# A change to a kernel

A Trainium2 kernel in raw Bass. Each change is traced through the code before it is run; then its result is given, and at the end why.

## The inputs

From the reference program:

~~~python
D_MODEL = 1024
BATCH = 1
SEQ = 1024
DEPTH = 2
GRID_W = 64
CTX_LEN = 256
EPS = 1e-6
NEG_INF = -1e30
HEAD_DIM = 64
N_Q_HEADS = (D_MODEL // 2) // HEAD_DIM
N_KV_HEADS = N_Q_HEADS // 4
Q_GROUP = N_Q_HEADS // N_KV_HEADS
WINDOW = 128
BLOCK = 128
ROPE_BASE = 10000.0
ATT_WIDTH = N_Q_HEADS * HEAD_DIM
KV_WIDTH = N_KV_HEADS * HEAD_DIM
GM_WIDTH = D_MODEL // 2
GM_GROUPS = 8
GM_GROUP_DIM = GM_WIDTH // GM_GROUPS
CHUNK = 128
Q_END = ATT_WIDTH
KV_END = Q_END + 2 * KV_WIDTH
IN_WIDTH = KV_END + 2 * GM_WIDTH
MIX_WIDTH = ATT_WIDTH + GM_WIDTH
POOL_SIZES = (2, 4, 8, 16)
POOL_GROUPS = len(POOL_SIZES)
POOL_GROUP_DIM = D_MODEL // POOL_GROUPS
D_FF_DENSE = 256 * ((8 * D_MODEL // 3 + 255) // 256)
N_EXPERTS = 8
TOP_K = 2
D_FF_EXPERT = 7 * D_MODEL // 2
N_EVEN = (DEPTH + 1) // 2
N_ODD = DEPTH // 2
kernel_name = "hybrid_window_gmlp_pool_moe_dit"
_drawn_inputs = setup_inputs
def setup_inputs(seed: int = 0) -> dict:
    key = jax.random.key(seed)
    ks = jax.random.split(key, 24)
    D = D_MODEL
    f32 = jnp.float32
    nrm = lambda k, shp, s: jax.random.normal(k, shp, f32) * s
    return {
        "x": nrm(ks[0], (BATCH, SEQ, D), 1.0),
        "c": nrm(ks[1], (BATCH, D), 1.0),
        "ctx": nrm(ks[2], (BATCH, CTX_LEN, D), 1.0),
        "c_ctx": nrm(ks[3], (D,), 1.0),
        "w_ada": nrm(ks[4], (DEPTH, D, 6 * D), D ** -0.5),
        "b_ada": nrm(ks[5], (DEPTH, 6 * D), 0.02),
        "w_in": nrm(ks[6], (N_EVEN, D, IN_WIDTH), D ** -0.5),
        "attn_sink": nrm(ks[7], (N_EVEN, N_Q_HEADS), 1.0),
        "gm_gain": 1.0 + nrm(ks[8], (N_EVEN, GM_WIDTH), 0.1),
        "gm_w_s": nrm(ks[9], (N_EVEN, GM_GROUPS, CHUNK, CHUNK), CHUNK ** -0.5),
        "gm_b_s": 1.0 + nrm(ks[10], (N_EVEN, GM_GROUPS, CHUNK), 0.1),
        "w_out": nrm(ks[11], (N_EVEN, MIX_WIDTH, D), MIX_WIDTH ** -0.5),
        "ffn_w_gate": nrm(ks[12], (N_EVEN, D, D_FF_DENSE), D ** -0.5),
        "ffn_w_up": nrm(ks[13], (N_EVEN, D, D_FF_DENSE), D ** -0.5),
        "ffn_w_down": nrm(ks[14], (N_EVEN, D_FF_DENSE, D), D_FF_DENSE ** -0.5),
        "pool_w": nrm(ks[15], (N_ODD, POOL_GROUPS, POOL_GROUP_DIM, POOL_GROUP_DIM), POOL_GROUP_DIM ** -0.5),
        "pool_scale": 1.0 + nrm(ks[16], (N_ODD, D), 0.1),
        "router_w": nrm(ks[17], (N_ODD, D, N_EXPERTS), D ** -0.5),
        "moe_w_gate": nrm(ks[18], (N_ODD, N_EXPERTS, D, D_FF_EXPERT), D ** -0.5),
        "moe_w_up": nrm(ks[19], (N_ODD, N_EXPERTS, D, D_FF_EXPERT), D ** -0.5),
        "moe_w_down": nrm(ks[20], (N_ODD, N_EXPERTS, D_FF_EXPERT, D), D_FF_EXPERT ** -0.5),
        "final_gain": 1.0 + nrm(ks[21], (D,), 0.1),
    }
def setup_inputs(seed=0):
    import zlib
    import numpy as np
    out = dict(_drawn_inputs(seed))
    spreads = {}
    factors = {'attn_sink': 31.127}
    for name, (base, spread) in spreads.items():
        noise = np.random.default_rng([zlib.crc32(name.encode()), seed]).standard_normal(out[name].shape)
        drawn = base * np.exp(spread * noise) if base else spread * noise
        out[name] = __import__('jax').numpy.asarray(drawn.astype(out[name].dtype))
    for name, factor in factors.items():
        out[name] = (out[name] * factor).astype(out[name].dtype)
    return out
~~~

## The kernel

This version passes the check below. Parts that the changes do not touch are left out, as marked.

~~~python
from contextlib import ExitStack
import numpy as np
import concourse.bass as bass
from concourse import mybir
P = 128
D = 1024
SEQ = 1024
CTX_LEN = 256
DEPTH = 2
GRID_W = 64
EPS = 1e-6
NEG_INF = -1e30
# ... lines 13 to 31 left out
TC = CTX_LEN // P
CHUNK_FF = 256
FB = CHUNK_FF // P
TOKENS = 512
TILES_PASS = TOKENS // P
# ... lines 37 to 40 left out
WIDTHS = (128, 144, 160) + tuple(range(256, TOKENS + 1, ROUND))
MAX_PASSES = N_EXPERTS + (TOP_K * SEQ - N_EXPERTS) // TOKENS
# ... lines 43 to 45 left out
def constants():
# ... lines 47 to 63 left out
    tile = [slice(i * P, (i + 1) * P) for i in range(TX)]
# ... lines 65 to 71 left out
    out["half_starts"] = (np.arange(TOKENS // ROUND) * 2 * ROUND).astype(f)
# ... lines 73 to 80 left out
    def sem(name):
        used.append(nc.alloc_semaphore(f"{phase}_{name}"))
        return used[-1]
    ctx.callback(clear)
    return sem
def modulation_phase(nc, mod, dram, keep, first_load):
    F, R = mybir.dt.float32, mybir.dt.float32r
    ACT, ALU = mybir.ActivationFunctionType, mybir.AluOpType
    ctx = ExitStack()
    with ctx:
        def sb(n, s, d=F):
            return ctx.enter_context(nc.sbuf_tensor(f"mod_{n}", s, d))
# ... lines 93 to 97 left out
        sem = phase_semaphores(nc, ctx, "mod")
        WBUF = 3
        w_sb = [sb(f"w{i}", [P, KD, 512]) for i in range(WBUF)]
        b_sb = [sb(f"b{i}", [P, 512]) for i in range(WBUF)]
        x_sb = sb("x", [P, TX + TC, D])
        c_col = sb("c", [P, 2, KD])
        c_silu = keep["c_silu"]
        lhs_mixed = sb("lhs_mixed", [P, KD, P])
        wide = [sb(f"wide{i}", [P, 512]) for i in range(2)]
        square = sb("square", [P, D])
        sums = sb("sums", [P, TX + TC])
        eps = sb("eps", [P, 1])
# ... lines 110 to 115 stand in the diff
        small_ld, x_ld = sem("small_ld"), [sem(f"x_ld{i}") for i in range(3)]
        w_ld = [sem(f"w_ld{i}") for i in range(WBUF)]
        silu, lhs, wide_mm, wide_out, col_mm, col_out = (
# ... lines 119 to 124 stand in the diff
        @block.sync
        def _(sp):
            sp.dma_start(c_col[:, 0, :], mod["c"].rearrange("a (k p) -> p (a k)", p=P)).then_inc(small_ld, 16)
            sp.dma_start(c_col[:, 1, :], mod["c_ctx"].rearrange("(k p) -> p k", p=P)).then_inc(small_ld, 16)
            sp.dma_start(keep["ident"][:, :], dram["ident"]).then_inc(small_ld, 16)
            x_tiles = mod["x"].rearrange("a (t p) d -> p (a t) d", p=P)
            def load_w(n):
                s = slice(n * 512, (n + 1) * 512)
                sp.dma_start(w_sb[n % WBUF][:, :, :], mod["w_ada"][0, :, s].rearrange("(k p) f -> p k f", p=P))\
# ... lines 134 to 144 left out
        def _(pe):
# ... lines 146 to 157 left out
                if n >= 2:
                    pe.wait_ge(col_out, n - 1)
                for j in range(4):
                    last = pe.matmul(col_ps[n % 2][:, j, :], wide[n % 2][:, j * P:(j + 1) * P],
                                     keep["ident"][:, 0:65:64], start=True, stop=True)
                last.then_inc(col_mm, 1)
            def turn():
                i = 0
                for g, (first, tiles, _) in enumerate(GROUPS):
# ... lines 167 to 173 stand in the diff
                        last.then_inc(turned, 1)
                        i += 1
            pe.wait_ge(small_ld, 48)
            for n in range(CHUNKS):
                products(n)
                if n >= 1:
                    columns(n - 1)
            columns(CHUNKS - 1)
            turn()
        @block.scalar
        def _(act):
# ... lines 185 to 187 left out
            for g, (first, tiles, _) in enumerate(GROUPS):
                act.wait_ge(x_ld[g], 16)
                for t in range(first, first + tiles):
                    if t:
                        act.wait_ge(squared, t)
                    act.activation(square[:, :], x_sb[:, t, :], ACT.Square, accum_out=sums[:, t:t + 1]).then_inc(squared, 1)
                act.wait_ge(squared, first + tiles)
                act.activation(root[:, first:first + tiles], sums[:, first:first + tiles], ACT.Sqrt, scale=1.0 / D,
                               bias=eps[:, 0:1]).then_inc(rooted, 1)
            act.wait_ge(col_out, CHUNKS)
            i = 0
# ... lines 199 to 212 stand in the diff
        def _(dve):
            dve.memset(eps[:, :], EPS).then_inc(eps_ok, 1)
            dve.wait_ge(silu, 1)
            dve.tensor_copy(lhs_mixed[:, :, 0:P // 2], c_silu[:, 0, :].unsqueeze(2).to_broadcast([P, KD, P // 2]))
            dve.tensor_copy(lhs_mixed[:, :, P // 2:P], c_silu[:, 1, :].unsqueeze(2).to_broadcast([P, KD, P // 2]))\
               .then_inc(lhs, 1)
            def sums_of(n):
                dve.wait_ge(wide_mm, n + 1)
                if n >= 2:
                    dve.wait_ge(col_mm, n - 1)
                dve.tensor_tensor(wide[n % 2][:, :], wide_ps[n % 2][:, :], b_sb[n % WBUF][:, :], ALU.add).then_inc(wide_out, 1)
            def columns_of(n):
                dve.wait_ge(col_mm, n + 1)
                vec, half = n // 2, (n % 2) * 4
                dve.tensor_scalar(keep["attn_cols"][:, 1 - vec, half:half + 4], col_ps[n % 2][:, :, 0], float(vec), None, ALU.add)
                dve.tensor_scalar(keep["attn_cols"][:, 3 - vec, half:half + 4], col_ps[n % 2][:, :, 1], float(vec), None, ALU.add)\
# ... lines 229 to 233 left out
            def normalize(g):
                first, tiles, _ = GROUPS[g]
                dve.wait_ge(rooted, g + 1)
                dve.reciprocal(rstd[:, first:first + tiles], root[:, first:first + tiles]).then_inc(inverted, 1)
                dve.wait_ge(inverted, g + 1)
                for t in range(first, first + tiles):
                    dve.tensor_scalar(x_sb[:, t, :], x_sb[:, t, :], rstd[:, t:t + 1], None, ALU.mult).then_inc(normed, 1)
            chunk(0)
            chunk(1)
            normalize(0)
            for n in range(2, CHUNKS):
                chunk(n)
            normalize(1)
# ... lines 247 to 258 stand in the diff
    ACT, ALU = mybir.ActivationFunctionType, mybir.AluOpType
    ctx = ExitStack()
    with ctx:
        def sb(n, s, d=F):
            return ctx.enter_context(nc.sbuf_tensor(f"proj_{n}", s, d))
        def ps(n, s):
            bank = ctx.enter_context(nc.psum_tensor(f"proj_{n}_ps", [P, 512], F))
            if len(s) == 3:
                return bank[:, 0:s[1] * s[2]].rearrange("p (a b) -> p a b", a=s[1])
            return bank[:, 0:s[1]]
        sem = phase_semaphores(nc, ctx, "proj")
# ... lines 270 to 282 left out
        turn_ps = [ps(f"turn{i}", [P, 4, P]) for i in range(2)]
# ... lines 284 to 290 left out
        rounded, split, mm, turned, turned_out, ready, chain, squared = (
            sem(n) for n in ("rounded", "split", "mm", "turned", "turned_out", "ready", "chain", "squared"))
# ... lines 293 to 322 left out
        def _(pe):
            def turn(u):
# ... lines 325 to 330 left out
                for j in range(4):
                    last = pe.transpose(turn_ps[i % 2][:, j, :], roped[i % 2][:, j * P:(j + 1) * P].bitcast(F),
                                        keep["ident"][:, :])
                last.then_inc(turned, 1)
# ... lines 335 to 344 left out
            for u, (i, t) in enumerate(UNITS):
                pe.wait_ge(split, i + 1)
# ... lines 347 to 349 left out
                here = slice(t * P, (t + 1) * P)
                for k in range(KD):
                    wh, wl = w_hi[i % 2][:, k, :], w_lo[i % 2][:, k, :]
                    pe.matmul(bank[:, :], keep["x_hi"][:, k, here], wh, start=(k == 0), stop=False)
                    pe.matmul(bank[:, :], keep["x_hi"][:, k, here], wl, start=False, stop=False)
                    last = pe.matmul(bank[:, :], keep["x_lo"][:, k, here], wh, start=False, stop=(k == KD - 1))
# ... lines 356 to 362 left out
        def _(act):
            def round_piece(i):
# ... lines 365 to 370 left out
                act.activation(w_hi[i % 2][:, :, :], raw[i % 2][:, :, :], ACT.Copy).then_inc(rounded, 1)
            def copy_turned(u):
                i = turns.index(u)
                piece, t = PIECES[UNITS[u][0]], UNITS[u][1]
                act.wait_ge(turned, i + 1)
                if i == 0:
                    act.wait_ge(summed, SUMS)
                if piece == "kv" and t == 0:
                    act.wait_ge(vec_mm, PROJ_VECTORS)
                    act.activation(keep["vec_part"][:, :], vec_ps[0:VEC_ROWS, :], ACT.Copy).then_inc(vec_out, 1)
                if piece[0] == "q":
                    to = keep["q_parts"][:, 4 * int(piece[1]):4 * int(piece[1]) + 4, t * P:(t + 1) * P]
                    act.activation(to, turn_ps[i % 2][:, :, :], ACT.Copy, scale=float(HEAD) ** -0.5).then_inc(turned_out, 1)
                else:
                    act.activation(keep["k_parts"][:, :, t * P:(t + 1) * P], turn_ps[i % 2][:, :, :], ACT.Copy)\
# ... lines 386 to 408 left out
        def _(dve):
# ... lines 410 to 414 left out
            def rest(i):
                dve.wait_ge(rounded, i + 1)
                dve.tensor_tensor(w_lo[i % 2][:, :, :], raw[i % 2][:, :, :], w_hi[i % 2][:, :, :].bitcast(F), ALU.subtract)\
                   .then_inc(split, 1)
# ... lines 419 to 449 left out
            for u, (i, t) in enumerate(UNITS):
# ... lines 451 to 455 left out
                if who[u] != "dve":
                    continue
# ... lines 458 to 463 left out
                if n >= 2:
                    dve.wait_ge(turned, n - 1)
                if PIECES[i] != "kv":
                    rotate(u, t, 4)
                    whole = with_cos[:, :].rearrange("p (h f) -> p h f", h=4)
                    upper, lower = (roped[n % 2].rearrange("p (h s f) -> p h s f", h=4, s=2)[:, :, s, :] for s in range(2))
                    link(dve.tensor_copy(upper, whole))
                    dve.tensor_tensor(lower, whole, upper.bitcast(F), ALU.subtract).then_inc(ready, 1)
                    continue
# ... lines 473 to 477 left out
                whole = with_cos[:, 0:P].rearrange("p (h f) -> p h f", h=2)
                parts = roped[n % 2].rearrange("p (h s d f) -> p h s d f", h=2, s=2, d=2)
                for d in range(2):
                    last = dve.tensor_copy(parts[:, :, 0, d, :], whole)
                link(last)
                for d in range(2):
                    last = dve.tensor_tensor(parts[:, :, 1, d, :], whole, parts[:, :, 0, d, :].bitcast(F), ALU.subtract)
                last.then_inc(ready, 1)
        @block.gpsimd
        def _(pool):
# ... lines 488 to 490 left out
            for j in range(MOD_LOADS):
# ... lines 492 to 494 left out
                rows = slice(j % 2 * D // 2, (j % 2 + 1) * D // 2)
# ... lines 496 to 499 left out
def attention_phase(nc, sink, w_ada, b_ada, gm, dram, keep):
    F, R = mybir.dt.float32, mybir.dt.float32r
    ACT, ALU, AX = mybir.ActivationFunctionType, mybir.AluOpType, mybir.AxisListType
    ctx = ExitStack()
    with ctx:
        def sb(n, s, d=F):
            return ctx.enter_context(nc.sbuf_tensor(f"att_{n}", s, d))
        def ps(n, s):
            return ctx.enter_context(nc.psum_tensor(f"att_{n}_ps", s, F))
        sem = phase_semaphores(nc, ctx, "att")
# ... lines 510 to 513 left out
        def top_sb(n, s, d=F):
            return ctx.enter_context(nc.sbuf_tensor(f"att_{n}", s, d, side="right"))
# ... lines 516 to 531 left out
        turn_ps = ps("turn", [P, 1024])
        out_ps = [ps(f"out{i}", [P, 512]) for i in range(2)]
        ld, made, scored, chain, minus_ok, exp_ok = (sem(n) for n in ("ld", "made", "scored", "chain", "minus", "exp"))
        turned, copied, valued, scaled, inverse_ok, written = (
            sem(n) for n in ("turned", "copied", "valued", "scaled", "inverse_ok", "written"))
# ... lines 537 to 547 left out
        def _(sp):
            sp.dma_start(prob[0][:, 0:3 * P], dram["mask"]).then_inc(ld, 16)
            sp.dma_start(sinks[:, :], sink[0, :].partition_broadcast(P)).then_inc(ld, 16)
            def load_mod(j):
# ... lines 552 to 554 left out
                rows = slice(j % 2 * D // 2, (j % 2 + 1) * D // 2)
# ... lines 556 to 571 left out
            for b in range(W_OUT_BLOCKS):
                k = slice(b * W_OUT_ROWS, (b + 1) * W_OUT_ROWS)
# ... lines 574 to 577 left out
        def _(pe):
            def score(s):
# ... lines 580 to 592 left out
                blocks = slice(1 if first == n * P else 0, (last - first) // P, 2)
# ... lines 594 to 596 left out
            def turn(s):
# ... lines 598 to 602 left out
                for j in range((last - first + CTX) // P):
                    x = pe.transpose(turn_ps[:, FAR + j * P:FAR + (j + 1) * P], prob[s % PROBS][:, j * P:(j + 1) * P],
                                     keep["ident"][:, :])
                x.then_inc(turned, 1)
            def value(g, quarter):
# ... lines 608 to 610 left out
                cols = slice(side * HEAD, (side + 1) * HEAD)
# ... lines 612 to 615 left out
                tiles = [(j, TX + j) for j in range(TC)] + [(TC + j, first // P + j) for j in range((last - first) // P)]
                parts = [(odd, m) for odd in range(2) for m in range(len(tiles))]
                for odd, m in parts[quarter * len(parts) // 4:(quarter + 1) * len(parts) // 4]:
                    at, tile = tiles[m]
                    out = out_ps[g % 2][odd * HEAD:(odd + 1) * HEAD, 0:GROUP // 2 * P].rearrange("p (a q) -> p a q", q=P)
                    x = pe.matmul(out, keep["v"][:, tile, cols], prob_t[g % 2][:, at, odd:GROUP:2, :],
                                  start=(m == 0), stop=(m == len(tiles) - 1))
# ... lines 623 to 723 left out
        def _(act):
            act.wait_ge(ld, 32)
            act.activation(ident_r[:, :], keep["ident"][:, :], ACT.Copy).then_inc(made, 1)
            act.activation(mask_r[:, :], prob[0][:, 0:3 * P], ACT.Copy).then_inc(made, 1)
            act.wait_ge(v_made, 2)
            act.activation(v_root[:, :], v_sum[:, :], ACT.Sqrt, scale=1.0 / GM, bias=eps[:, 0:1]).then_inc(v_rooted, 1)
            def exps(s):
# ... lines 731 to 734 left out
                if s >= PROBS:
                    act.wait_ge(turned, s - PROBS + 1)
# ... lines 737 to 739 left out
            def copy_turned(s):
# ... lines 741 to 743 left out
                act.wait_ge(turned, s + 1)
                if g >= 2:
                    act.wait_ge(valued, g - 1)
                act.activation(prob_t[g % 2][:, 0:keys // P, h, :],
                               turn_ps[:, FAR:FAR + keys].rearrange("p (a q) -> p a q", q=P), ACT.Copy).then_inc(copied, 1)
# ... lines 749 to 754 left out
            for half in range(2):
                act.wait_ge(w_turned, half + 1)
                act.activation(keep["w_s_t"][:, 4 * half:4 * half + 4, :], w_s_ps[:, 4 * half:4 * half + 4, :], ACT.Copy)
# ... lines 758 to 764 left out
def mixer_output_phase(nc, gm, ffn_w, dram, keep):
    F, R = mybir.dt.float32, mybir.dt.float32r
    ACT, ALU = mybir.ActivationFunctionType, mybir.AluOpType
    ctx = ExitStack()
    with ctx:
        def sb(n, s, d=F):
            return ctx.enter_context(nc.sbuf_tensor(f"mix_{n}", s, d))
# ... lines 772 to 776 left out
        sem = phase_semaphores(nc, ctx, "mix")
# ... lines 778 to 782 left out
        first = ctx.enter_context(nc.sbuf_tensor("mix_first", [VEC_ROWS, 2, P], F, side="right"))
# ... lines 784 to 787 left out
        eps, ssum, sroot, srstd = (
            ctx.enter_context(nc.sbuf_tensor(f"mix_{n}", [P, w], F, side="right"))
# ... lines 790 to 798 left out
        turn_ps = [ps(f"turn{i}", [P, 4, P]) for i in range(2)]
        y_ps = [ps(f"y{i}", [P, 512]) for i in range(4)]
        col_ps, gate_ps = turn_ps[1].rearrange("p a b -> p (a b)")[:, 0:4 * VEC_ROWS].rearrange("p (j r) -> p j r", r=VEC_ROWS), y_ps[2:4]
# ... lines 802 to 804 left out
        turned, cat_rounded, cat_split, y_mm, y_read, x_ok, squared, s_root, s_rstd, x_normed = (
            sem(n) for n in ("turned", "cat_rounded", "cat_split", "y_mm", "y_read", "x_ok", "squared", "s_root",
# ... lines 807 to 812 left out
        def by_feature(t, half):
            return keep["att"][:, :, t * P:(t + 1) * P] if half == 0 else turn_ps[t % 2][:, :, :]
        assert nc.sbuf_base <= keep["ffn_x_at"] and keep["ffn_x_at"] + KD * 2 * (TOKENS + CHUNK_FF) * 4 <= nc.sbuf_top
# ... lines 816 to 849 left out
        def _(pe):
# ... lines 851 to 863 left out
            def turn(t):
# ... lines 865 to 870 left out
                for j in range(4):
                    x = pe.transpose(turn_ps[t % 2][:, j, :], keep["u"][:, t, j * P:(j + 1) * P], keep["ident"][:, :])
                x.then_inc(turned, 1)
# ... lines 874 to 882 left out
            def first_tile(b):
                pe.wait_ge(w_split, b + 1)
                pe.wait_ge(cat_split, 1 + b * KB // 4)
                for k in range(b * KB, (b + 1) * KB):
                    for half in range(2):
                        bank, cols = y_ps[half], slice(half * 512, (half + 1) * 512)
# ... lines 889 to 893 left out
            def project(t):
# ... lines 895 to 899 left out
                for half in range(2):
# ... lines 901 to 904 left out
                    cols = slice(half * 512, (half + 1) * 512)
# ... lines 906 to 925 left out
        def _(act):
            def round_w(b):
                k = slice(b * KB, (b + 1) * KB)
                act.wait_ge(w_ld[b], 16)
                act.activation(w_hi[:, k, :], w_raw[:, k, :], ACT.Copy).then_inc(w_rounded, 1)
            def round_half(t, half):
                if half:
                    act.wait_ge(turned, t + 1)
                if t >= 2 and half == 0:
                    act.wait_ge(y_mm, t - 1)
                act.activation(cat_hi[t % 2][:, 4 * half:4 * half + 4, :], by_feature(t, half), ACT.Copy)\
# ... lines 937 to 940 left out
            def norm(t):
# ... lines 942 to 948 left out
                act.activation(x_norm[t], x_new[t % 2][:, :], ACT.Copy, scale=srstd[:, t:t + 1]).then_inc(x_normed, 1)
            def ready_tokens(k):
# ... lines 951 to 953 left out
                act.activation(ffn_x_raw[:, k, 1, :], tok_ps[k % 2][:, :], ACT.Identity, scale=ffn_cols[:, 0, k:k + 1],
                               bias=ffn_cols[:, 1, k:k + 1]).then_inc(tok_whole, 1)
                act.wait_ge(tok_whole, k + 1)
                act.activation(ffn_x[:, k, 0, :], ffn_x_raw[:, k, 1, :], ACT.Copy).then_inc(tok_rounded, 1)
# ... lines 958 to 960 left out
            for half in range(2):
                act.wait_ge(gate_mm, half + 1)
                act.activation(keep["gate0"][:, half * 512:(half + 1) * 512], gate_ps[half][:, :], ACT.Copy).then_inc(gate_ok, 1)
# ... lines 964 to 973 left out
        def _(dve):
            dve.memset(eps[:, :], EPS).then_inc(eps_ok, 1)
            def rest_w(b):
                k = slice(b * KB, (b + 1) * KB)
                dve.wait_ge(w_rounded, b + 1)
                dve.tensor_tensor(w_lo[:, k, :], w_raw[:, k, :], w_hi[:, k, :].bitcast(F), ALU.subtract).then_inc(w_split, 1)
            def gate(g):
                cols = slice(g * HEAD, (g + 1) * HEAD)
# ... lines 982 to 984 left out
            def rest_half(t, half):
                dve.wait_ge(cat_rounded, 2 * t + half + 1)
                dve.tensor_tensor(cat_lo[t % 2][:, 4 * half:4 * half + 4, :], by_feature(t, half),
                                  cat_hi[t % 2][:, 4 * half:4 * half + 4, :].bitcast(F), ALU.subtract).then_inc(cat_split, 1)
# ... lines 989 to 1014 left out
            def split_tokens(k):
                dve.wait_ge(tok_rounded, k + 1)
                dve.tensor_tensor(ffn_x[:, k, 1, :], ffn_x_raw[:, k, 1, :], ffn_x[:, k, 0, :].bitcast(F), ALU.subtract)\
# ... lines 1018 to 1043 left out
def pool_phase(nc, pool_scale, ident, dram, keep):
    F, R = mybir.dt.float32, mybir.dt.float32r
    ACT, ALU = mybir.ActivationFunctionType, mybir.AluOpType
    ctx = ExitStack()
    with ctx:
        def sb(n, s, d=F):
            return ctx.enter_context(nc.sbuf_tensor(f"pool_{n}", s, d))
# ... lines 1051 to 1055 left out
        sem = phase_semaphores(nc, ctx, "pool")
# ... lines 1057 to 1075 left out
        turn_ps = [ps(f"turn{i}", [P, 4, P]) for i in range(2)]
        y_ps = [ps(f"y{i}", [P, 512]) for i in range(4)]
        turned, turned_out = sem("turned"), sem("turned_out")
# ... lines 1079 to 1100 left out
        def _(pe):
            def difference(t):
# ... lines 1103 to 1109 left out
                for g in range(G):
                    cols = slice(g * GD, (g + 1) * GD)
# ... lines 1112 to 1121 left out
            def turn(t):
                for half in range(2):
# ... lines 1124 to 1126 left out
                    for j in range(4):
                        k = 4 * half + j
                        m = pe.transpose(turn_ps[half][:, j, :], diff[t % 2][:, k * P:(k + 1) * P], ident[:, :])
                    m.then_inc(turned, 1)
# ... lines 1131 to 1150 left out
        def _(act):
# ... lines 1152 to 1159 left out
            def round_h(t):
                if t >= READY:
                    act.wait_ge(h_ok, t + 1 - READY)
                act.activation(h_hi[:, t, :], h[t % READY], ACT.Copy).then_inc(h_rounded, 1)
# ... lines 1164 to 1166 left out
            def copy(t):
                for half in range(2):
                    act.wait_ge(diffed, 2 * t + half + 1)
                    if t >= 2:
                        act.wait_ge(turned, 2 * (t - 1))
                    act.activation(diff[t % 2][:, half * 512:(half + 1) * 512], diff_ps[half][:, :], ACT.Copy)\
                       .then_inc(copied, 1)
            def copy_turned(t):
                for half in range(2):
                    act.wait_ge(turned, 2 * t + half + 1)
                    if t >= 2:
                        act.wait_ge(y_mm, t - 1)
                    act.activation(diff_t[t % 2][:, 4 * half:4 * half + 4, :], turn_ps[half][:, :, :], ACT.Copy)\
                       .then_inc(turned_out, 1)
            def norm(t):
# ... lines 1182 to 1184 left out
                act.activation(x_norm[:, t, :], x[:, t, :], ACT.Copy, scale=rstd[:, TX + t:TX + t + 1]).then_inc(normed, 1)
            round_h(0)
            act.activation(band_hi[:, :, :, :], band[:, :, :, :], ACT.Copy).then_inc(tables_ok, 1)
            round_h(1)
            act.activation(edge_hi[:, :, :, :], edge[:, :, :, :], ACT.Copy).then_inc(tables_ok, 1)
# ... lines 1190 to 1207 left out
        def _(dve):
# ... lines 1209 to 1230 left out
            def split_h(t):
                dve.wait_ge(h_rounded, t + 1)
                dve.tensor_tensor(h_lo[:, t, :], h[t % READY], h_hi[:, t, :].bitcast(F), ALU.subtract).then_inc(h_split, 1)
# ... lines 1234 to 1236 left out
            dve.tensor_tensor(band_lo[:, :, 0:3:2, :], band[:, :, 0:3:2, :], band_hi[:, :, 0:3:2, :].bitcast(F), ALU.subtract)\
# ... lines 1238 to 1246 left out
            for t in range(TX):
# ... lines 1248 to 1260 left out
                for half in range(2):
                    cols = slice(half * 512, (half + 1) * 512)
# ... lines 1263 to 1270 left out
def routing_phase(nc, router_w, dram, keep):
    F, I = mybir.dt.float32, mybir.dt.int32
    ACT, ALU, AX = mybir.ActivationFunctionType, mybir.AluOpType, mybir.AxisListType
    ctx = ExitStack()
    with ctx:
        def sb(n, s, d=F):
            return ctx.enter_context(nc.sbuf_tensor(f"route_{n}", s, d))
# ... lines 1278 to 1282 left out
        sem = phase_semaphores(nc, ctx, "route")
        E = N_EXPERTS
        router = sb("router", [P, KD, E])
        before = sb("before", [P, P])
# ... lines 1287 to 1291 left out
        h = [sb(f"h{i}", [P, TOKENS]) for i in range(2 * KD)]
# ... lines 1293 to 1310 left out
        M = MAX_PASSES_PAD
        started, ended, here, part, counts = (sb(n, [P, M, E]) for n in ("started", "ended", "here", "part", "counts"))
        count, above, table_f = sb("count", [P, M]), sb("above", [P, M, len(WIDTHS)]), sb("table_f", [P, 2, M])
        width_of = sb("width_of", [P, len(WIDTHS)])
        half_of, halves = sb("half_of", [P, TOKENS // ROUND]), sb("halves", [P, E, TOKENS // ROUND])
# ... lines 1316 to 1324 left out
        turn_ps = [ps(f"turn{i}", [P, TOKENS]) for i in range(3)]
        logit_t_ps = [ps(f"logit_t{g}", [P, TOKENS]) for g in range(2)]
# ... lines 1327 to 1329 left out
        list_ps = turn_ps[0]
        ld, turned, h_ok, logit_mm, chain, exp_ok, either_ok, ranked, placed, listed = (
            sem(n) for n in ("ld", "turned", "h_ok", "logit_mm", "chain", "exp_ok", "either_ok", "ranked",
# ... lines 1333 to 1349 left out
        def _(pe):
# ... lines 1351 to 1358 left out
            for g in range(2):
                for k in range(KD):
# ... lines 1361 to 1363 left out
                    for t in range(4):
                        m = pe.transpose(turn_ps[i % 3][:, t * P:(t + 1) * P], x[:, 4 * g + t, k * P:(k + 1) * P],
                                         keep["ident"][:, :])
                    m.then_inc(turned, 1)
# ... lines 1368 to 1385 left out
        def _(act):
            for i in range(2 * KD):
                k = i % KD
                act.wait_ge(turned, i + 1)
                act.activation(h[i][:, :], turn_ps[i % 3][:, :], ACT.Identity, scale=keep["moe_cols"][:, 0, k:k + 1],
# ... lines 1391 to 1394 left out
        def _(dve):
# ... lines 1396 to 1402 left out
            for g in range(2):
                dve.wait_ge(logit_t_mm, g + 1)
                dve.tensor_copy(logits_t[:, g * TOKENS:(g + 1) * TOKENS], logit_t_ps[g][0:E, :]).then_inc(logit_t_out, 1)
# ... lines 1406 to 1421 left out
            dve.tensor_tensor(gap[:, :], best[:, :, 1], best[:, :, 0], ALU.subtract).then_inc(gap_ok, 1)
# ... lines 1423 to 1434 left out
            dve.tensor_scalar(small["over"][:, :], chose, float(TOKENS), None, ALU.is_gt)
            dve.tensor_tensor(halves[:, :, :], chose.unsqueeze(2).to_broadcast([P, E, TOKENS // ROUND]),
                              half_of[:, :].unsqueeze(1).to_broadcast([P, E, TOKENS // ROUND]), ALU.is_gt)
# ... lines 1438 to 1440 left out
            link(dve.tensor_scalar(small["gap2"][:, :], small["half"][:, :], float(-ROUND), float(TOKENS), ALU.mult, ALU.add))
            link(dve.tensor_tensor(small["gap2"][:, :], small["gap2"][:, :], small["over"][:, :], ALU.mult))
            link(dve.tensor_scalar(small["room"][:, :], small["gap2"][:, :], -1.0, float(TOKENS), ALU.mult, ALU.add))
# ... lines 1444 to 1446 left out
            link(dve.tensor_tensor(starts[:, :], ends[:, :], small["passes"][:, :], ALU.subtract))
# ... lines 1448 to 1450 left out
            link(dve.scalar_tensor_tensor(slots[:, :, :], over_tiles(starts[:, :]), float(TOKENS), ranks[:, :, :],
# ... lines 1452 to 1459 left out
            dve.tensor_tensor(hot[:, :, :], from_tile[:, :, 0:L], from_tile[:, :, 1:L + 1], ALU.subtract)
# ... lines 1461 to 1464 left out
            link(dve.tensor_tensor(above_lane[:, :].rearrange("p (i t) -> p i t", i=TOP_K),
                                   token_f[:, :].unsqueeze(1).to_broadcast([P, TOP_K, TX]),
                                   lane_no[:, :].rearrange("p (i t) -> p i t", i=TOP_K), ALU.subtract))
            link(dve.tensor_tensor(in_tile[:, :, 0, :], above_lane[:, :].unsqueeze(2).to_broadcast([P, M2, L]),
                                   spare_starts[:, :].unsqueeze(1).to_broadcast([P, M2, L]), ALU.subtract))
# ... lines 1470 to 1477 left out
            link(dve.tensor_tensor(part[:, :, :], by_expert(starts[:, :]), by_pass, ALU.subtract))
            dve.tensor_tensor(here[:, :, :], started[:, :, :], ended[:, :, :], ALU.mult)
# ... lines 1480 to 1482 left out
            link(dve.tensor_tensor(counts[:, :, :], counts[:, :, :], here[:, :, :], ALU.mult))
            dve.reduce_sum(count[:, :], counts[:, :, :], AX.X)
            link(dve.tensor_tensor(part[:, :, :], here[:, :, :], by_expert(expert_of[:, :]), ALU.mult))
# ... lines 1486 to 1495 left out
def output_phase(nc, keep, out):
    F, I = mybir.dt.float32, mybir.dt.int32
    ACT, ALU = mybir.ActivationFunctionType, mybir.AluOpType
    ctx = ExitStack()
    with ctx:
        def sb(n, s, d=F):
            return ctx.enter_context(nc.sbuf_tensor(f"out_{n}", s, d))
        sem = phase_semaphores(nc, ctx, "out")
# ... lines 1504 to 1513 left out
        def _(pool):
            for stored in keep["out_st"]:
                pool.wait_ge(stored, 16 * TX // 2)
            whole = out.rearrange("a s d -> (a s) d")
            for t in range(N):
                pool.wait_ge(done, t + 1)
                pool.indirect_dma_start(whole, bass.IndirectOffsetOnAxis(ap=keep["row_now"][:, t:t + 1], axis=0), x[t], None,
# ... lines 1521 to 1548 left out
def expert_mlp_phase(nc, name, shape, weights, columns, ident, rows_of, y_rows, table, aside=None, gate_row=None, results=None, y_out=None, x_rows=None, early=None, pooled=None, x2=None, pool_mod=None):
    F, R = mybir.dt.float32, mybir.dt.float32r
# ... lines 1551 to 1554 left out
    with ctx:
        def sb(n, s, d=F):
            return ctx.enter_context(nc.sbuf_tensor(f"{name}_{n}", s, d))
        def ps(n):
            return ctx.enter_context(nc.psum_tensor(f"{name}_{n}", [P, TOKENS], F))
# ... lines 1560 to 1562 left out
        sem = phase_semaphores(nc, ctx, name)
# ... lines 1564 to 1571 left out
        x = sb("x", [P, KD, 2, TOKENS], R)
# ... lines 1573 to 1578 left out
        h_full = sb("h_full", [P, FB, TOKENS])
        x_full = h_full
        h = [sb(f"h{i}", [P, FB, 2, TOKENS], R) for i in range(2)]
        y_t = sb("y_t", [P, KD, TOKENS])
# ... lines 1583 to 1628 left out
        def each_width(eng, who, body):
            if table is None:
                for p in range(passes):
                    body(p, TOKENS, False, lambda follows: None)
# ... lines 1633 to 1658 left out
            with nc.body(head, valid_engines=this):
# ... lines 1660 to 1668 left out
                for k, width in enumerate(WIDTHS):
                    with nc.body(node(k + 1, k + 1), valid_engines=this):
                        leaving = body(p, width, 2 * width < TOKENS - 2 * ROUND, load_width)
# ... lines 1672 to 1802 left out
        def _(pe):
# ... lines 1804 to 1825 left out
            def hidden(p, c, par, width, narrow):
# ... lines 1827 to 1829 left out
                for f in range(FB):
                    for bank, w_hi, w_lo, split, freed, done in (
                            (g_ps[f], g_hi[par], g_lo[par], g_split, silu_done, g_done),
                            (u_ps[f], u_hi[par], u_lo[par], u_split, h_whole, u_done)):
                        if f == 0:
                            pe.wait_ge(split, n + W0 + 1)
# ... lines 1836 to 1857 left out
            def turn_result(p, width, narrow):
                tiles = -(-width // P)
                if narrow:
                    pe.wait_ge(y_whole, p + 1)
                for t in range(tiles):
# ... lines 1863 to 1865 left out
                    for half in range(2):
# ... lines 1867 to 1872 left out
                        final = t == tiles - 1 and half == 1
                        last.then_inc(y_turned, KD - (2 * tiles - 1) if final else 1)
            def hidden_few(p, c, par):
# ... lines 1876 to 1881 left out
                for side, split in enumerate((g_split, u_split)):
                    pe.wait_ge(split, n + W0 + 1)
# ... lines 1884 to 1898 left out
            def down_few(p, c, par):
# ... lines 1900 to 1909 left out
                for half in range(2):
                    cols = slice(half * 512, (half + 1) * 512)
# ... lines 1912 to 1953 left out
        def _(act):
            act.sem_inc(silu_done, H0)
            act.sem_inc(y_left, O0)
            def round_up(n, par, raw, hi, loaded, rounded, freed, count):
                act.wait_ge(freed, count)
                act.wait_ge(loaded[par], (n - par) * 8 + 16)
                act.activation(hi[par][:, :, :], raw[par][:, :, :], ACT.Copy).then_inc(rounded, 1)
# ... lines 1961 to 1979 left out
            def round_hidden(p, c, par, f, width):
# ... lines 1981 to 1983 left out
                act.activation(h[par][:, f, 0, 0:width], h_full[:, f, 0:width], ACT.Copy).then_inc(h_rounded, 1)
            def ready_tokens(p):
                act.wait_ge(u_done, p * C * FB + U0)
                act.wait_ge(h_split, p * C * FB + H0)
                for k in range(KD):
                    act.wait_ge(x_turned, p * KD + k + 1 + X0)
                    act.wait_ge(x_split, p * KD + k - 1 + 2)
                    act.activation(x_full[:, k % 2, :], x_ps[k % 4][:, :], ACT.Identity,
                                   scale=columns[:, 0, k:k + 1], bias=columns[:, 1, k:k + 1]).then_inc(x_whole, 1)
                    act.wait_ge(x_whole, p * KD + k + 1)
                    act.activation(x[:, k, 0, :], x_full[:, k % 2, :], ACT.Copy).then_inc(x_rounded, 1)
# ... lines 1995 to 1997 left out
            def round_few(p, c, par):
# ... lines 1999 to 2001 left out
                act.activation(h[par][:, :, 0, 0:P], u_ps[par][:, 0:CHUNK_FF].rearrange("p (f q) -> p f q", f=FB), ACT.Copy)\
# ... lines 2003 to 2021 left out
            def one_pass(p, width, narrow, load_width):
# ... lines 2023 to 2036 left out
                def pooled_squares(tiles):
                    act.wait_ge(pool_x_ld, TILES_PASS * 16)
                    act.wait_ge(y_stored[1], 16)
                    for t in tiles:
# ... lines 2041 to 2065 left out
                tiles = -(-width // P)
                for t in range(TILES_PASS):
                    if t < tiles:
# ... lines 2069 to 2072 left out
                        act.activation(y_out[:, t, 0:D // 2], y_ps[2 * t % 4][:, :], ACT.Copy, scale=weight_at(t))\
                           .then_inc(y_left, TILES_PASS - tiles + 1 if t == tiles - 1 else 1)
# ... lines 2075 to 2088 left out
        def _(dve):
# ... lines 2090 to 2102 left out
            def rest(n, par, raw, hi, lo, rounded, split):
                dve.wait_ge(rounded, n + 1)
                dve.tensor_tensor(lo[par][:, :, :], raw[par][:, :, :], hi[par][:, :, :].bitcast(F), ALU.subtract).then_inc(split, 1)
# ... lines 2106 to 2118 left out
            def add_up(p, c, f, width):
                dve.wait_ge(u_done, (p * C + c) * FB + f + 1 + U0)
                add_halves(h_full[:, f, TOKENS // 2:TOKENS // 2 + width], u_ps[f], width)
            def whole(p, c, f, width, narrow):
                n = p * C + c
                up = u_ps[f][:, 0:width]
                if narrow:
                    up = h_full[:, f, TOKENS // 2:TOKENS // 2 + width]
# ... lines 2127 to 2131 left out
            def rest_hidden(p, c, par, f, width):
                n = p * C + c
                dve.wait_ge(h_rounded, n * FB + f + 1)
                dve.tensor_tensor(h[par][:, f, 1, 0:width], h_full[:, f, 0:width], h[par][:, f, 0, 0:width].bitcast(F),
                                  ALU.subtract).then_inc(h_split, 1)
# ... lines 2137 to 2147 left out
            def split_tokens(p, k):
                dve.wait_ge(x_rounded, p * KD + k + 1)
                dve.tensor_tensor(x[:, k, 1, :], x_full[:, k % 2, :], x[:, k, 0, :].bitcast(F),
                                  ALU.subtract).then_inc(x_split, 1)
# ... lines 2152 to 2156 left out
            def rest_few(p, c, par):
                dve.wait_ge(h_rounded, (p * C + c + 1) * FB)
                dve.tensor_tensor(h[par][:, :, 1, 0:P], u_ps[par][:, 0:CHUNK_FF].rearrange("p (f q) -> p f q", f=FB),
                                  h[par][:, :, 0, 0:P].bitcast(F), ALU.subtract).then_inc(h_split, FB)
            def pass_of_few(p, load_width):
# ... lines 2162 to 2178 left out
                for half in range(2):
                    cols = slice(half * 512, (half + 1) * 512)
# ... lines 2181 to 2186 left out
            def one_pass(p, width, narrow, load_width):
# ... lines 2188 to 2192 left out
                def step(c, par, share=2, rest_next=True):
# ... lines 2194 to 2199 left out
                    whole(p, c, 0, width, narrow)
# ... lines 2201 to 2209 left out
                    whole(p, c, 1, width, narrow)
# ... lines 2211 to 2262 left out
                tiles = -(-width // P)
                for t in range(tiles):
# ... lines 2265 to 2268 left out
                    dve.tensor_scalar(y_out[:, t, D // 2:D], y_ps[(2 * t + 1) % 4][:, :], weight_at(t), None, ALU.mult)\
                       .then_inc(y_right, TILES_PASS - tiles + 1 if t == tiles - 1 else 1)
# ... lines 2271 to 2282 left out
def backbone(nc, a, tables, out):
    F, R, I = mybir.dt.float32, mybir.dt.float32r, mybir.dt.int32
    dram = dict(tables)
    for name, shape, dtype in (("pool_mod", [4, D], F), ("x2", [SEQ, D], F), ("x3", [SEQ + TOKENS, D], F),
                               ("xn", [SEQ + TOKENS, D], F)):
        dram[name] = nc.dram_tensor(f"scratch_{name}", shape, dtype).ap()
    outer = ExitStack()
    with outer:
        outer.enter_context(nc.allow_non_contiguous_dma(reason="small vectors and tables, one number to a partition"))
        def sb(stack, n, s, d=F):
            return stack.enter_context(nc.sbuf_tensor(n, s, d))
        keep = {
            "ident": sb(outer, "ident", [P, P]),
            "ffn_cols": sb(outer, "ffn_cols", [P, 3, KD]),
            "moe_cols": sb(outer, "moe_cols", [P, 3, KD]),
            "weight": sb(outer, "weight", [P, TOP_K, TX]),
            "token_of": sb(outer, "token_of", [P, LISTED_TILES], I),
# ... lines 2300 to 2312 left out
        with left:
            keep["attn_cols"] = left.enter_context(nc.sbuf_tensor("attn_cols", [P, 4, KD], F))
            keep["c_silu"] = left.enter_context(nc.sbuf_tensor("c_silu", [P, 2, KD], F))
            with right:
# ... lines 2317 to 2349 left out
                with nc.sbuf_tensor("mod_sum", [P, len(REST_VECTORS) - PROJ_VECTORS, D], F) as keep["mod_sum"]:
# ... lines 2351 to 2401 left out
        class results:
# ... lines 2403 to 2405 left out
            def name_rows(pool, p):
                here = bass.ds(p * TILES_PASS, TILES_PASS)
                pool.tensor_copy(keep["row_now"][:, :], keep["token_of"][:, here]).then_inc(named, 1)
# ... lines 2409 to 2416 left out
            def finish_rows(pool):
                ALU = mybir.AluOpType
                tiles, square, gain = keep["out_early"][:, 0:2, :], keep["out_early"][:, 2, :], keep["out_gain"]
                mean, guess, part = (keep["out_norm"][:, i * TX:(i + 1) * TX] for i in range(3))
                whole = out.rearrange("a (t p) d -> (a t) p d", p=P)
# ... lines 2422 to 2426 left out
                def load(n):
# ... lines 2428 to 2430 left out
                    pool.dma_start(tiles[:, n % 2, :], dram["x3"][t * P:(t + 1) * P, :]).then_inc(keep["out_ld"][n % 2], 16)
# ... lines 2432 to 2454 left out
                for t in range(TX):
# ... lines 2456 to 2459 left out
                    pool.dma_start(whole[t], x).then_inc(keep["out_st"][t % 2], 16)
# ... lines 2461 to 2496 left out
~~~

## The check

Each version is built for the chip and then run in the instruction-level simulator with its race detector on. The run must end, and the outputs must be finite and agree with the reference within bounds. A version can fail by a data race, a semaphore race, a deadlock, NaN or inf, wrong values, a read of memory that it has not written, or a refusal by the build. The simulator fills memory that was never written with NaN and refuses most reads of bytes that still belong to an earlier tile. The race detector takes semaphore waits and drains, with what follows from them, as order. Queue order serves between TensorE's matmuls and transposes, except in the row-tile case below; on another engine it does not order a compute instruction's write after an earlier compute instruction's read, whatever the distance. It also counts as data races, when nothing orders them, two engines on one PSUM bank and 32-partition quadrant, reads included; two matmuls from different row tiles of one tiling mode into one bank and quadrant; and two Pool instructions in which different Q7 cores both read or both write the same 16 partitions, the cores being counted from each operand's start partition. A wait on an engine's compute instruction covers its earlier compute instructions. Most reads of SBUF or PSUM bytes last written under another tensor's name are refused, padding included.

## Change 1, to the kernel above

~~~diff
--- before.py
+++ after.py
@@ -110,6 +110,7 @@
         root = sb("root", [P, TX + TC])
         rstd = sb("rstd", [P, TX + TC])
         x_full = sb("x_full", [P, 2, TOKENS])
+        x_dve = sb("x_dve", [P, TOKENS])
         wide_ps = [ps(f"wide{i}", [P, 512]) for i in range(2)]
         col_ps = [ps(f"col{i}", [P, 4, 2]) for i in range(2)]
         turn_ps = [ps(f"turn{i}", [P, TOKENS]) for i in range(3)]
@@ -119,6 +120,11 @@
             sem(n) for n in ("silu", "lhs", "wide_mm", "wide_out", "col_mm", "col_out"))
         squared, rooted, inverted, normed, eps_ok = (sem(n) for n in ("squared", "rooted", "inverted", "normed", "eps_ok"))
         turned, whole, rounded, split = sem("turned"), sem("whole"), sem("rounded"), sem("split")
+        dve_whole, dve_rounded = sem("dve_whole"), sem("dve_rounded")
+        def on_dve(i):
+            return i % 4 == 3
+        def of_act(i):
+            return i - i // 4
         CHUNKS = 2 * D // 512
         GROUPS = [(0, 4, 0), (4, 4, 0), (TX, TC, 2)]
         block = ctx.enter_context(nc.Block())
@@ -167,7 +173,10 @@
                     pe.wait_ge(normed, first + tiles)
                     for k in range(KD):
                         if i >= 3:
-                            pe.wait_ge(whole, i - 2)
+                            if on_dve(i - 3):
+                                pe.wait_ge(dve_whole, (i - 3) // 4 + 1)
+                            else:
+                                pe.wait_ge(whole, of_act(i - 2))
                         for t in range(tiles):
                             last = pe.transpose(turn_ps[i % 3][:, t * P:(t + 1) * P],
                                                 x_sb[:, first + t, k * P:(k + 1) * P], keep["ident"][:, :])
@@ -199,14 +208,18 @@
             for first, tiles, col in GROUPS:
                 w = tiles * P
                 for k in range(KD):
+                    if on_dve(i):
+                        i += 1
+                        continue
+                    n = of_act(i)
                     act.wait_ge(turned, i + 1)
-                    if i >= 2:
-                        act.wait_ge(split, i - 1)
-                    act.activation(x_full[:, i % 2, 0:w], turn_ps[i % 3][:, 0:w], ACT.Identity,
+                    if n >= 2:
+                        act.wait_ge(split, n - 1)
+                    act.activation(x_full[:, n % 2, 0:w], turn_ps[i % 3][:, 0:w], ACT.Identity,
                                    scale=keep["attn_cols"][:, col, k:k + 1], bias=keep["attn_cols"][:, col + 1, k:k + 1])\
                        .then_inc(whole, 1)
-                    act.wait_ge(whole, i + 1)
-                    act.activation(keep["x_hi"][:, k, first * P:first * P + w], x_full[:, i % 2, 0:w], ACT.Copy)\
+                    act.wait_ge(whole, n + 1)
+                    act.activation(keep["x_hi"][:, k, first * P:first * P + w], x_full[:, n % 2, 0:w], ACT.Copy)\
                        .then_inc(rounded, 1)
                     i += 1
         @block.vector
@@ -247,12 +260,22 @@
             columns_of(CHUNKS - 1)
             normalize(2)
             i = 0
-            for first, tiles, _ in GROUPS:
+            for first, tiles, col in GROUPS:
                 for k in range(KD):
-                    dve.wait_ge(rounded, i + 1)
-                    here = slice(first * P, (first + tiles) * P)
-                    dve.tensor_tensor(keep["x_lo"][:, k, here], x_full[:, i % 2, 0:tiles * P],
-                                      keep["x_hi"][:, k, here].bitcast(F), ALU.subtract).then_inc(split, 1)
+                    here, w = slice(first * P, (first + tiles) * P), tiles * P
+                    if on_dve(i):
+                        dve.wait_ge(turned, i + 1)
+                        dve.tensor_scalar(x_dve[:, 0:w], turn_ps[i % 3][:, 0:w], keep["attn_cols"][:, col, k:k + 1],
+                                          keep["attn_cols"][:, col + 1, k:k + 1], ALU.mult, ALU.add).then_inc(dve_whole, 1)
+                        dve.wait_ge(dve_whole, i // 4 + 1)
+                        dve.tensor_copy(keep["x_hi"][:, k, here], x_dve[:, 0:w]).then_inc(dve_rounded, 1)
+                        dve.wait_ge(dve_rounded, i // 4 + 1)
+                        dve.tensor_tensor(keep["x_lo"][:, k, here], x_dve[:, 0:w], keep["x_hi"][:, k, here].bitcast(F), ALU.subtract)
+                    else:
+                        n = of_act(i)
+                        dve.wait_ge(rounded, n + 1)
+                        dve.tensor_tensor(keep["x_lo"][:, k, here], x_full[:, n % 2, 0:w],
+                                          keep["x_hi"][:, k, here].bitcast(F), ALU.subtract).then_inc(split, 1)
                     i += 1
 def projection_phase(nc, w_in, w_ada, dram, keep):
     F, R = mybir.dt.float32, mybir.dt.float32r
~~~

### Trace

1. The hunks in order.
   - `x_dve`, SBUF [P, 512] fp32, 2 KiB a partition, is added.
   - Semaphores `dve_whole` and `dve_rounded` and helpers `on_dve` (i % 4 == 3) and `of_act` (i - i // 4) are added.
   - PE `turn()`: the wait that frees bank `turn_ps[i % 3]` is split by who read item i - 3.
   - ACT loop: items on DVE are skipped, and `x_full`, `whole` and `split` are indexed by n.
   - DVE loop: items 3, 7, 11, 15, 19, 23 run scale-and-shift, rounding and remainder through `x_dve`; the others use n.

2. Numbering. The groups of 4, 4 and 2 tiles with KD = 8 give i = 0..23. `of_act(i)` must equal the ACT items below i. At i=3 it gives 3 (0,1,2), at i=4 it gives 3, at i=6 it gives 5 (0,1,2,4,5), at i=22 it gives 17. All three engines advance `i` on every item: ACT does so before its `continue`, and DVE at the foot of the loop. Items 3, 7 fall in group 0, 11, 15 in group 1 and 19, 23 in group 2, so `col` is 0, 0, 2 on both engines. The counts hold.

3. PE bank reuse. Does each write to `turn_ps[i % 3]` follow the read of item i - 3?
   - i=3 waits `whole` >= `of_act(1)` = 1, item 0.
   - i=5 waits `of_act(3)` = 3, item 2.
   - i=6 waits `dve_whole` >= 3//4+1 = 1, item 3's `tensor_scalar`, the only reader of that bank.
   - i=7 waits `whole` >= `of_act(5)` = 4, items 0,1,2,4.
   - i=14 waits `dve_whole` >= 11//4+1 = 3, item 11.
   - i=22 waits `dve_whole` >= 5, item 19.
   - i=23 waits `whole` >= `of_act(21)` = 16, which is 21 items minus five.

   The increments sit on the reading instructions themselves, so they fire on completion. The bank is free at each write.

4. ACT and DVE now both read PSUM. The Trainium skill's PSUM page counts even two reads on one bank and quadrant as a collision. Can ACT and DVE meet on one bank? DVE item 3 reads bank 0, and ACT items 4 and 5 read banks 1 and 2. ACT item 6 reads bank 0 but needs `turned` >= 7, which PE issues only after `dve_whole` >= 1. In reverse, DVE item 3 needs `turned` >= 4, which follows `whole` >= 1, ACT's read of item 0. The banks' owners hand over through PE each time. The wide and col banks are idle for DVE by then, and no bank is added.

5. `x_full` under new indexing. ACT n writes `x_full[n % 2]` and must follow readers of n - 2. For n=3 (i=4): `split` >= 2 means DVE remainders n=0 and 1. The n=1 remainder itself waited for `rounded` >= 2, so ACT's own copy out of slot 1 is also finished. For n=2 the wait is `split` >= 1. For n=17 (i=22) it is `split` >= 16, through n=15. DVE at n waits `rounded` >= n+1, and each ACT item adds one. Slot parity agrees on both sides.

6. `x_dve` between uses. The DVE remainder of item 3,
   `dve.tensor_tensor(keep["x_lo"][:, k, here], x_dve[:, 0:w], ...)`,
   has no `then_inc`, and item 7's `tensor_scalar` overwrites `x_dve`. Queue order does not order that write after that read. Does anything else?
   - Item 7's own wait is `turned` >= 8. PE item 7 waits `whole` >= 4, and ACT n=3 waits only `split` >= 2, meaning DVE items 0 and 1. That path alone does not cover item 3.
   - The second path: before item 7, DVE passes item 6 with n=5 and waits `rounded` >= 6. ACT's n=5 waited `split` >= 4. The fourth `split` comes from n=3, which is item 4, issued on DVE after item 3's remainder.

   A wait on item 4's remainder covers the earlier item 3 one. The chain is DVE 3, DVE 4 `split`, ACT 6, `rounded` 6, DVE wait, DVE 7.

7. The same chain in general. For item 4m+3, item 4m+6 has n = 3m+5, and ACT waits `split` >= 3m+4. That increment belongs to n = 3m+3, item 4m+4. At m=4, items 19 to 23: ACT item 22, n=17, waits `split` >= 16, given by n=15, item 20. So item 23's overwrite follows item 19's read. The chain holds at every reuse, with exactly one item to spare.

8. Reads after writes inside a DVE item. `tensor_copy` reads `x_dve` after `wait_ge(dve_whole, i // 4 + 1)`: 1 at item 3, 6 at item 23. The remainder reads `x_hi` after `wait_ge(dve_rounded, i // 4 + 1)`. Both match the number of increments so far, and only DVE increments them.

9. The scalar operands. `attn_cols` is written by DVE in `columns_of`, and item 3 now reads it on DVE as a pointer scalar. The Trainium skill's VectorE page warns that such a read is stale when it directly follows the write with no semaphore between. Is there one? ACT executes `act.wait_ge(col_out, CHUNKS)` with CHUNKS = 4 before its loop. DVE's items 0 to 2 wait for `rounded`, which comes after. The exact increment of `col_out` stands in left-out lines, but ACT's old read of the same columns requires it to follow the writes. The order is carried through `rounded` >= 1 before item 3.

10. Legality and values. `tensor_scalar` has one PSUM tensor input, fp32, and two fp32 [P,1] scalars. The output is in SBUF. Mult then add equals ACT's `scale * in + bias`. `tensor_copy` into fp32r `x_hi` is the rounding form already used for `roped`, and the remainder subtracts the `bitcast(F)` view. All operands start at partition 0. Width w is 512, or 256 in group 2, and the read slice is the slice just written, so `x_dve` never yields unwritten bytes. `x_hi` and `x_lo` get all 24 (k, group) pieces, with disjoint bytes between ACT and DVE.

11. Progress. DVE item 3 needs `turned` 4, which needs `whole` 1. ACT item 4 needs `turned` 5 (`whole` 2) and `split` 2. PE item 6 needs `dve_whole` 1. ACT item 6 needs `split` 4, that is DVE item 4, which needs only `rounded` 4 from ACT item 4. PE items 8 and 16 need `normed` 8 and 10, finished before DVE's loop. Item 23 needs `turned` 24, behind `whole` 16. Each need points to an earlier item, so no cycle appears.

12. End of phase. Item 23's remainder carries no increment. The old code had no printed wait on the final `split` either, so the handover to the projection and the clears rest on the end of the block. Its instructions are not printed. The new semaphores come from the same `sem`, so they join `used`.

13. Space. Printed buffers of the phase come to about 110 KiB: w 48, x 40, b 6, and lhs_mixed, wide, square, x_full 4 each. `x_hi` and `x_lo` over 1280 tokens would add 80 KiB. Other kept tensors are left out, so the total against about 208 KiB cannot be formed. The growth of 2 KiB is small, but a refusal is a residual risk.

14. Weighing. No fault was found in counts, banks, reuse or operands. The riskiest new access is the overwrite of `x_dve` after a remainder without an increment. It is closed by `act.wait_ge(split, n - 1)` at ACT item 4m+6 together with DVE's `dve.wait_ge(rounded, n + 1)`. The forecast is a pass, with unseen space and the block's end as the remaining doubt.

Verdict before the run: it passes the check (chance of passing: 86 in 100).

### Result

The version passed the check. It also gave the right result on a Trainium2 chip.

## Why change 1 passed

A near version failed with a data race:

~~~text
PsumBankConflict: PSUM bank conflict (core 0): Activation READ(mod_turn2_ps) and the earlier PE WRITE(mod_turn2_ps) both use PSUM bank 6, partitions 0-31, and nothing orders them: the earlier instruction is PE instruction #72 and engine Activation is only synchronized with PE instructions through #60.
Prior Instruction I-160 :  PE Matmult out=[dt.float32@mod_turn2_ps_set+384:[[512, 128], [1, 128]]] in=[dt.float32@ident_set:[[128, 128], [1, 128]], dt.float32@mod_x_set+3712:[[10240, 128], [1, 128]]] start_tensor_calc=True stop_tensor_calc=True is_transpose=True tile_size=(128, 128) tile_position=(0, 0)  update:S[mod_turned]++1
[cut]
~~~

From that version to this one:

~~~diff
--- before.py
+++ after.py
@@ -125,5 +125,5 @@
             return i % 4 == 3
         def of_act(i):
-            return i - (i + 1) // 4
+            return i - i // 4
         CHUNKS = 2 * D // 512
         GROUPS = [(0, 4, 0), (4, 4, 0), (TX, TC, 2)]
~~~

The easiest place to break is PE's reuse of a `turn_ps` bank when ACT read item i - 3 but item i - 2 belongs to DVE. At i=5 the bank is `turn_ps[2]`, last read by ACT for item 2. PE waits `pe.wait_ge(whole, of_act(i - 2))`. With `return i - i // 4`, `of_act(3)` is 3: items 0, 1 and 2 have been read.

The near version's `i - (i + 1) // 4` gives the same value for every item that ACT handles and one less for items 3, 7, 11, 15, 19 and 23. At i=5 it gives 2, so item 2's read is not covered. The message shows this pair. The write has column offset 384 (t=3) and x offset 3712 = 3·1024 + 5·128 (k=5), which is item 5, PE instruction #72. ACT is synchronized only through #60, twelve transposes earlier, the end of item 2. The same shortfall would occur at i=9, 13, 17 and 21 (not run as the first error).

The rule is in the PSUM skill page and the check: two engines on one bank and quadrant need an order. The other reuses wait on `dve_whole` when item i - 3 is DVE's. `x_dve` is protected by ACT's `act.wait_ge(split, n - 1)` at item 4m+6, followed by DVE's wait on `rounded`.

The trace in hindsight. The forecast was right. Step 3 decided it: it worked i=5 as "`of_act(3)` = 3, item 2", the very value that the near version gets wrong. Steps 6 and 7 rightly close `x_dve`, but step 7 ends falsely: "with exactly one item to spare". The slack is zero: ACT item 4m+6 waits `split` >= 3m+4, which is item 4m+4, the first increment after the remainder; one count less reaches only item 4m+2. Steps 9, 12 and 13 rested in part on left-out lines: the increment of `col_out`, the end of the block, and the kept tensors. The pass settles the space and shows no fault reported at the block's end or in the scalar columns; the chip result was right as well.

To carry over. When a ring of PSUM banks gets a second reading engine and one count is split into two, evaluate the index helper also at the items that the other engine takes, and check that each reuse wait includes the last read of that bank.
